# A change to a kernel

A Trainium2 kernel in Tile. Each change is traced through the code before it is run; then its result is given, and at the end why.

## The inputs

From the reference program:

~~~python
D_MODEL = 1024
BATCH = 1
SEQ = 512
DEPTH = 2
CHUNK = 64
RET_HEADS = 4
RET_DK = 128
RET_DV = 256
RET_QK = RET_HEADS * RET_DK
RET_V = RET_HEADS * RET_DV
ROPE_BASE = 10000.0
HG_HEADS = 8
HG_DK = 128
HG_DV = 128
HG_K = HG_HEADS * HG_DK
HG_V = HG_HEADS * HG_DV
HG_BLOCK = 16
SWA_HQ = 16
SWA_HKV = 4
SWA_HD = 64
SWA_Q = SWA_HQ * SWA_HD
SWA_KV = SWA_HKV * SWA_HD
SWA_WINDOW = 128
SWA_WIN_CHUNKS = SWA_WINDOW // CHUNK
D_FF = 2816
N_EXPERTS = 8
TOP_K = 2
D_EXP = 3584
N_DENSE = (DEPTH + 1) // 2
N_MOE = DEPTH // 2
LN_EPS = 1e-5
RMS_EPS = 1e-6
DN_ALPHA = (2.0 * DEPTH) ** 0.25
DN_BETA = (8.0 * DEPTH) ** -0.25
IN_SPLITS = (RET_QK, RET_QK, RET_V, RET_V,
             HG_K, HG_K, HG_V, HG_V,
             SWA_Q, SWA_KV, SWA_KV,
             D_MODEL, D_MODEL, D_MODEL)
N_IN = sum(IN_SPLITS)
kernel_name = "hybrid_retention_hgrn2_swa_moe_deepnorm"
_drawn_inputs = setup_inputs
def setup_inputs(seed: int = 0) -> dict:
    key = jax.random.key(seed)
    ks = jax.random.split(key, 24)
    f32 = jnp.float32
    D = D_MODEL
    def nrm(k, shape, scale):
        return jax.random.normal(k, shape, f32) * scale
    return {
        'x': nrm(ks[0], (BATCH, SEQ, D), 1.0),
        'ln_in_g': 1.0 + nrm(ks[1], (D,), 0.02),
        'ln_in_b': nrm(ks[2], (D,), 0.02),
        'w_in': nrm(ks[3], (DEPTH, D, N_IN), D ** -0.5),
        'ret_w_out': nrm(ks[4], (DEPTH, RET_V, D), DN_BETA * RET_V ** -0.5),
        'hgrn_lower_bounds': 1.0 + nrm(ks[5], (DEPTH, HG_K), 0.5),
        'hgrn_norm_g': 1.0 + nrm(ks[6], (DEPTH, HG_DV), 0.02),
        'hgrn_w_out': nrm(ks[7], (DEPTH, HG_V, D), DN_BETA * HG_V ** -0.5),
        'swa_sinks': nrm(ks[8], (DEPTH, SWA_HQ), 0.5),
        'swa_w_out': nrm(ks[9], (DEPTH, SWA_Q, D), DN_BETA * SWA_Q ** -0.5),
        'w_o': nrm(ks[10], (DEPTH, D, D), DN_BETA * D ** -0.5),
        'ln_mix_g': 1.0 + nrm(ks[11], (DEPTH, D), 0.02),
        'ln_mix_b': nrm(ks[12], (DEPTH, D), 0.02),
        'ffn_w_gate': nrm(ks[13], (N_DENSE, D, D_FF), D ** -0.5),
        'ffn_w_up': nrm(ks[14], (N_DENSE, D, D_FF), D ** -0.5),
        'ffn_w_down': nrm(ks[15], (N_DENSE, D_FF, D), DN_BETA * D_FF ** -0.5),
        'moe_router': nrm(ks[16], (N_MOE, D, N_EXPERTS), D ** -0.5),
        'moe_w_gate': nrm(ks[17], (N_MOE, N_EXPERTS, D, D_EXP), D ** -0.5),
        'moe_w_up': nrm(ks[18], (N_MOE, N_EXPERTS, D, D_EXP), D ** -0.5),
        'moe_w_down': nrm(ks[19], (N_MOE, N_EXPERTS, D_EXP, D), DN_BETA * D_EXP ** -0.5),
        'ln_ffn_g': 1.0 + nrm(ks[20], (DEPTH, D), 0.02),
        'ln_ffn_b': nrm(ks[21], (DEPTH, D), 0.02),
    }
def setup_inputs(seed=0):
    import zlib
    import numpy as np
    out = dict(_drawn_inputs(seed))
    spreads = {}
    factors = {'hgrn_norm_g': 8.0, 'swa_sinks': 8.0}
    for name, (base, spread) in spreads.items():
        noise = np.random.default_rng([zlib.crc32(name.encode()), seed]).standard_normal(out[name].shape)
        drawn = base * np.exp(spread * noise) if base else spread * noise
        out[name] = __import__('jax').numpy.asarray(drawn.astype(out[name].dtype))
    for name, factor in factors.items():
        out[name] = (out[name] * factor).astype(out[name].dtype)
    return out
~~~

## The kernel

This version passes the check below. Parts that the changes do not touch are left out, as marked.

~~~python
import math
from contextlib import ExitStack
import numpy as np
import concourse.bass as bass
import concourse.tile as tile
from concourse import mybir
F32 = mybir.dt.float32
FR = mybir.dt.float32r
BF = mybir.dt.bfloat16
F16 = mybir.dt.float16
I32 = mybir.dt.int32
U8 = mybir.dt.uint8
# ... lines 13 to 15 left out
PSUM = bass.MemoryType.PSUM
DRAM = bass.MemoryType.DRAM
P = 128
D = 1024
S = 512
NJ = S // P
KD = D // P
DEPTH = 2
RH, RDK, RDV = 4, 128, 256
HH = 8
HQ, HKV, HD = 16, 4, 64
GQ = HQ // HKV
DFF = 2816
KF = DFF // P
NE = 8
DEXP = 3584
KE = DEXP // P
LN_EPS = 1e-5
RMS_EPS = 1e-6
ALPHA = (2.0 * DEPTH) ** 0.25
# ... lines 36 to 41 stand in the diff
OFF = np.concatenate([[0], np.cumsum(SPLITS)]).tolist()
RQ, RK, RV, RG, HGQ, HGF, HGI, HGG, SQ, SK, SV, GA, GB, GC = range(14)
def swa_heads():
    return [(gp, i, par) for gp in range(HKV // 2) for i in range(GQ) for par in range(2)]
def col_chunk(w, cols):
    k = w.shape[0] // P
    return w[:, cols].reshape(k, P, len(cols)).transpose(1, 0, 2).reshape(P, -1)
def wide_chunks(w, cols, per):
    k = w.shape[0] // P
    t = w[:, cols].reshape(k // per, per, P, len(cols)).transpose(0, 2, 1, 3)
    return [t[i].reshape(P, -1) for i in range(k // per)]
def r_(a, n):
    return list(range(a, a + n))
def layer_stream(w_in, ret, hg, swa, w_o):
    def cols(part, a, n=128):
        return col_chunk(w_in, r_(OFF[part] + a, n))
    def wide(part, a):
        return wide_chunks(w_in, r_(OFF[part] + a, 512), 2)
    def gated(gate, wy):
        g = [cols(gate, 128 * d) for d in range(KD)]
        y = [col_chunk(wy, r_(128 * d, 128)) for d in range(KD)]
        o = g[:GATE_AHEAD]
        for d in range(KD):
            o.append(y[d])
            o += g[d + GATE_AHEAD:d + GATE_AHEAD + 1]
        return o
    def head(h):
        return [cols(HGF, 128 * h), cols(HGQ, 128 * h)]
    def ret_head(h):
        return [cols(RQ, 128 * h), cols(RK, 128 * h)]
    rows = []
    for gp, i, par in swa_heads():
        rows += r_(64 * ((2 * gp + par) * GQ + i), 64)
    out = wide(HGI, 0)
# ... lines 76 to 83 stand in the diff
    out += gated(GB, hg)
    out += gated(GA, ret)
    for half in range(2):
        out += wide_chunks(w_o, r_(512 * half, 512), 2)
    return np.ascontiguousarray(np.stack(out))
def ffn_stream(wg, wu, wd):
    out = []
    for f in range(KF):
        out.append(col_chunk(wg, r_(128 * f, 128)))
        out.append(col_chunk(wu, r_(128 * f, 128)))
    for half in range(2):
        out += wide_chunks(wd, r_(512 * half, 512), 2)
    return np.ascontiguousarray(np.stack(out))
def moe_gu(wg, wu):
    a = wg.reshape(NE, KD, P, KE, P)
    b = wu.reshape(NE, KD, P, KE, P)
    t = np.stack([a, b], 0)
    return np.ascontiguousarray(t.transpose(1, 4, 0, 3, 2, 5)).reshape(NE, KE, 2, P, KD * P)
def moe_down(wd):
    t = wd.reshape(NE, 4, 7, P, KD, P)
    return np.ascontiguousarray(t.transpose(0, 4, 1, 3, 2, 5)).reshape(NE, KD, 4, P, 7 * P)
def constants():
    c = {}
    c["ident"] = np.eye(P, dtype=np.float32)
    half = RDK // 2
    inv = (1.0 / (np.float32(10000.0) ** np.linspace(0.0, 1.0, half, dtype=np.float32))).astype(np.float32)
    ang = np.arange(S, dtype=np.float32)[None, :] * inv[:, None]
    cs, sn = np.cos(ang).astype(np.float32), np.sin(ang).astype(np.float32)
    c["rot"] = np.stack([np.concatenate([cs, cs], 0), np.concatenate([-sn, sn], 0)], 1)
    t = np.arange(S)[None, :] - np.arange(P)[:, None]
    dec = []
    for h in range(RH):
        lg = math.log(1.0 - 2.0 ** (-5.0 - h))
        dec.append(np.where(t >= 0, np.exp(np.maximum(t, 0) * lg) * RDK ** -0.5, 0.0))
    c["decay"] = np.ascontiguousarray(np.stack(dec, 1)).astype(np.float32)
# ... lines 119 to 126 left out
    c["iota"] = np.ascontiguousarray(np.broadcast_to(np.arange(CAP, dtype=np.float32)[None, :], (P, CAP)))
    e = np.arange(NE, dtype=np.float32)
# ... lines 129 to 132 left out
    c["tok"] = tk
    return c
class Stream:
    def __init__(self, nc, pool, ahead, raws, parts, half):
        self.nc, self.pool, self.ahead, self.raws, self.parts, self.half = nc, pool, ahead, raws, parts, half
# ... lines 138 to 140 left out
    def _prep(self):
        nc = self.nc
        ap = self.todo.pop(0)
        n = ap.shape[-1]
        raw = self.pool.tile([P, 1024], F32, name="raw", bufs=self.raws)
        nc.sync.dma_start(raw[:, :n], ap)
        hi = self.pool.tile([P, 1024], FR, name="whi", bufs=self.parts)
        lo = self.pool.tile([P, 1024], F16 if self.half else FR, name="wlo", bufs=self.parts)
        if self.half:
            nc.scalar.activation(hi[:, :n], raw[:, :n], AF.Copy, scale=WS)
            nc.vector.scalar_tensor_tensor(lo[:, :n], raw[:, :n], WS, hi[:, :n].bitcast(F32),
                                           op0=OP.mult, op1=OP.subtract)
        else:
            nc.scalar.activation(hi[:, :n], raw[:, :n], AF.Copy)
            nc.vector.tensor_tensor(lo[:, :n], raw[:, :n], hi[:, :n].bitcast(F32), OP.subtract)
        self.ready.append((hi, lo))
    def fill(self, n=None):
        while self.todo and len(self.ready) < (n or self.ahead):
            self._prep()
    def take(self, n=1):
        self.fill(n)
        r = [self.ready.pop(0) for _ in range(n)]
# ... lines 163 to 166 left out
def body(tc, A, out, dbg=None):
    nc = tc.nc
    es = ExitStack()
    const = es.enter_context(tc.tile_pool(name="const", bufs=1))
    es_h = ExitStack()
    spool = es_h.enter_context(tc.tile_pool(name="stream", bufs=1))
    hpool = es_h.enter_context(tc.tile_pool(name="hT", bufs=1))
    psM = es.enter_context(tc.tile_pool(name="psM", bufs=4, space=PSUM))
# ... lines 175 to 181 stand in the diff
    def load_const(name, shape, dt=F32):
        t = const.tile(shape, dt, name=name)
        G.dma_start(t, A[name])
# ... lines 185 to 190 stand in the diff
    V.memset(eps_ln, LN_EPS)
    eps_rms = const.tile([P, 1], F32, name="eps_rms")
    V.memset(eps_rms, RMS_EPS)
    zero1 = const.tile([P, 1], F32, name="zero1")
    V.memset(zero1, 0.0)
    def split_evac(ps, hi, lo, src_f32=None):
        SC.activation(hi, ps, AF.Copy)
        V.tensor_tensor(lo, ps, hi.bitcast(F32), OP.subtract)
    def mm3(ps, whi, wlo, xhi, xlo, first, last):
        T.matmul(ps, whi, xhi, start=first, stop=False)
        T.matmul(ps, whi, xlo, start=False, stop=False)
        T.matmul(ps, wlo, xhi, start=False, stop=last)
    hbuf = []
    def ln_tile(pool, j, r, gb, bb, hT, to_out):
        st = pool.tile([P, 2, 6], F32, name="ln_st", bufs=2)
        for q in range(2):
            V.bn_stats(st[:, q], r[:, 512 * q:512 * q + 512])
        mv = pool.tile([P, 4], F32, name="ln_mv", bufs=2)
        V.bn_aggr(mv[:, 0:2], st)
# ... lines 210 to 213 left out
        if to_out is not None:
            SY.dma_start(to_out[j * P:(j + 1) * P], r)
            return
        SC.dma_start(hbuf[0][j * P:(j + 1) * P], r)
        for kk in range(2):
            tp = psM.tile([P, 4, P], F32, name="mx")
            for k in range(4):
                T.transpose(tp[:, k], r[:, (4 * kk + k) * P:(4 * kk + k + 1) * P], ident)
            split_evac(tp, hT[0][:, 4 * kk:4 * kk + 4, j * P:(j + 1) * P],
                       hT[1][:, 4 * kk:4 * kk + 4, j * P:(j + 1) * P])
    def new_hT():
        hi = hpool.tile([P, KD, S], FR, name="hThi")
        lo = hpool.tile([P, KD, S], FR, name="hTlo")
        return hi, lo
    def new_hbuf(n):
        hb = dram.tile([S, D], F32, name=f"hspill{n}")
        hbuf[:] = [hb]
    def proj_f(hT, kn=KD):
        whi, wlo = stream.next()
        ps = psA.tile([P, S], F32, name="acc")
# ... lines 234 to 239 stand in the diff
        pss = []
        for i in range(n):
            ps = psA.tile([P, S], F32, name="acc")
            pss.append(ps)
        for th in range(2):
            tk = slice(256 * th, 256 * th + 256)
            for ps, (whi, wlo) in zip(pss, ws):
                for k in range(KD):
                    sl = slice(k * P, (k + 1) * P)
                    mm3(ps[:, tk], whi[:, sl], wlo[:, sl], hT[0][:, k, tk], hT[1][:, k, tk], k == 0, k == KD - 1)
        return pss
    def proj_t(xT, kn, per, n):
        pss = []
        for j in range(NJ):
            ps = psA.tile([P, n], F32, name="acc")
            pss.append(ps)
        def tile_(j, k, w, q):
            tj = slice(j * P, (j + 1) * P)
            sl = slice(q * n, (q + 1) * n)
            T.matmul(pss[j], xT[0][:, k, tj], w[0][:, sl], start=(k == 0), stop=False)
            T.matmul(pss[j], xT[0][:, k, tj], w[1][:, sl], start=False, stop=False)
            T.matmul(pss[j], xT[1][:, k, tj], w[0][:, sl], start=False, stop=(k == kn - 1))
        nch = kn // per
        last = min(4, nch)
        for c in range(nch - last):
            w = stream.next()
# ... lines 266 to 276 stand in the diff
        SC.dma_start(gb, rows(g_ap))
        bb = pool.tile([P, D], F32, name="ln_b", bufs=1)
        SC.dma_start(bb, rows(b_ap))
        old = hbuf[0]
        rs = []
        for j in range(NJ):
            r = pool.tile([P, D], F32, name="ln_r", bufs=4)
            SC.dma_start(r, old[j * P:(j + 1) * P])
            rs.append(r)
        new_hbuf(nxt)
        for half in range(2):
            pss = proj_t(xT, kn, per, 512)
            for j in range(NJ):
                sl = slice(512 * half, 512 * half + 512)
                V.scalar_tensor_tensor(rs[j][:, sl], rs[j][:, sl], ALPHA, pss[j], op0=OP.mult, op1=OP.add)
        hT = new_hT()
        for j in range(NJ):
            ln_tile(pool, j, rs[j], gb, bb, hT, None)
            if after is not None:
                after(j, hT)
        return hT
    def add_stream(name, n):
        stream.add([A[name][i] for i in range(n)])
    add_stream("w_l0", A["w_l0"].shape[0])
    add_stream("w_ffn", A["w_ffn"].shape[0])
    add_stream("w_l1", A["w_l1"].shape[0])
    hT = new_hT()
    new_hbuf("in")
    with tc.tile_pool(name="ln0", bufs=1) as pool:
        rs = []
        for j in range(NJ):
            r = pool.tile([P, D], F32, name="ln_r", bufs=4)
            SY.dma_start(r, A["x"][j * P:(j + 1) * P])
            rs.append(r)
            if j == 0:
                gb = pool.tile([P, D], F32, name="ln_g", bufs=1)
                SY.dma_start(gb, rows(A["ln_in_g"]))
                bb = pool.tile([P, D], F32, name="ln_b", bufs=1)
                SY.dma_start(bb, rows(A["ln_in_b"]))
# ... lines 316 to 319 left out
    with tc.tile_pool(name="cm", bufs=1) as pool:
        cm = pool.tile([P, NJ, P], F32, name="cm")
        G.dma_start(cm, A["cmask"])
# ... lines 323 to 325 left out
    G.dma_start(hng, A["hgrn_norm_g"].rearrange("l d -> (l d)")[None, :].broadcast_to([P, DEPTH * P])
                .rearrange("p (l d) -> p l d", l=DEPTH))
    sinks = const.tile([P, DEPTH, 2, 2, GQ], F32, name="sinks")
    G.dma_start(sinks.rearrange("p l a b i -> p (l a b i)"), rows(A["sinks"]))
    lbt = const.tile([P, DEPTH, HH], F32, name="lbt")
    G.dma_start(lbt, A["lower"])
    lbs = const.tile([P, 6, HH], F32, name="lbs")
    ad = []
    for i in range(2):
        t = const.tile([P, NJ, P], F32, name=f"adiag{i}")
        V.memset(t, 0.0)
        ad.append(t)
# ... lines 338 to 349 left out
    rt = const.tile([P, KD, 2, NE], FR, name="rt")
    tri = const.tile([P, P], BF, name="tri")
    tok = const.tile([P, NJ, 2], BF, name="tokb")
    with tc.tile_pool(name="rtr", bufs=1) as pool:
        raw = pool.tile([P, KD, NE], F32, name="rraw")
        G.dma_start(raw, A["router"])
        SC.activation(rt[:, :, 0], raw, AF.Copy)
        V.tensor_tensor(rt[:, :, 1], raw, rt[:, :, 0].bitcast(F32), OP.subtract)
        tri32 = pool.tile([P, P], F32, name="tri32")
        G.dma_start(tri32, A["tri"])
        V.tensor_copy(tri, tri32)
        tok32 = pool.tile([P, NJ, 2], F32, name="tok32")
        G.dma_start(tok32, A["tok"])
        V.tensor_copy(tok, tok32)
# ... lines 364 to 367 left out
    def gated_norm(pool, o_j, n, gate_j, width):
        ss = pool.tile([P, 2, NJ], F32, name="ss", bufs=2)
        scr = pool.tile([P, width], F32, name="scr", bufs=1)
        for j in range(n):
            SC.activation(scr, o_j[j], AF.Square, accum_out=ss[:, 0, j:j + 1])
        SC.activation(ss[:, 1, :n], ss[:, 0, :n], AF.Sqrt, bias=eps_rms, scale=1.0 / width)
        V.reciprocal(ss[:, 1, :n], ss[:, 1, :n])
        for j in range(n):
            V.scalar_tensor_tensor(gate_j[j], o_j[j], ss[:, 1, j:j + 1], gate_j[j], op0=OP.mult, op1=OP.mult)
    def to_branch(gate, c0, br, k):
        tp = psM.tile([P, NJ, P], F32, name="mx")
        for j in range(NJ):
# ... lines 380 to 387 stand in the diff
    def ret_qk(pool, hT, rot):
        qk = []
        for which in range(2):
            ps = proj_f(hT)
            sw = pool.tile([P, S], F32, name="sw", bufs=2)
            SC.activation(sw[0:64], ps[64:128], AF.Copy)
            SC.activation(sw[64:128], ps[0:64], AF.Copy)
            t = pool.tile([P, S], F32, name="rqk", bufs=4)
            V.tensor_tensor(t, ps, rot[:, 0], OP.mult)
            G.tensor_tensor(sw, sw, rot[:, 1], OP.mult)
            G.tensor_tensor(t, t, sw, OP.add)
            qk.append(t)
        return qk
    def ret_head(pool, h, qk, v, g, decay):
        hh = h % 2
        q, k = qk
        pt = []
        for i in range(NJ):
            n = S - i * P
            ps = psM.tile([P, S], F32, name="mx")
            T.matmul(ps[:, :n], k[:, i * P:(i + 1) * P], q[:, i * P:], start=True, stop=True)
# ... lines 409 to 423 stand in the diff
        k = pool.tile([P, S], F32, name="hk", bufs=2)
        SC.activation(f, ps, AF.Sigmoid)
        SC.activation(k, ps, AF.Sigmoid, scale=-1.0)
        if layer > 0:
            V.tensor_scalar(f, f, lbs[:, 4, h:h + 1], lbs[:, 3, h:h + 1], op0=OP.mult, op1=OP.add)
            V.tensor_scalar(k, k, lbs[:, 4, h:h + 1], None, op0=OP.mult)
        ps = proj_f(hT)
        q = pool.tile([P, S], F32, name="hq", bufs=3)
# ... lines 432 to 438 stand in the diff
            return t.rearrange("p (b two h) -> p b two h", two=2, h=hw)
        def double(hw):
            nb = S // (2 * hw)
            cv, ev = bl(c, hw), bl(e, hw)
            G.tensor_tensor(ev[:, :, 0], ev[:, :, 0],
                            cv[:, :, 1, hw - 1:hw].broadcast_to([P, nb, hw]), OP.mult)
# ... lines 445 to 447 left out
        SC.activation(e1[:, :, 0], c1[:, :, 1], AF.Copy)
        G.memset(e1[:, :, 1], 1.0)
# ... lines 450 to 457 left out
        qd = pool.tile([P, S], F32, name="hqd", bufs=2)
        kd = pool.tile([P, S], F32, name="hkd", bufs=2)
        qdv, kdv = bl(qd, 16), bl(kd, 16)
        V.tensor_tensor(qdv[:, :, 0], qv[:, :, 0], rv[:, :, 0], OP.mult)
        V.tensor_tensor(qdv[:, :, 1], qv[:, :, 1], cv[:, :, 1], OP.mult)
        G.tensor_tensor(kdv[:, :, 0], kv[:, :, 0], ev[:, :, 0], OP.mult)
        V.tensor_tensor(kdv[:, :, 1], kv[:, :, 1], rv[:, :, 1], OP.mult)
        ql, kl = {}, {}
        for hw in (32, 64, 128, 256):
            double(hw // 2)
            nb = S // (2 * hw)
            ql[hw] = pool.tile([P, nb, hw], F32, name=f"ql{hw}", bufs=2)
# ... lines 470 to 475 stand in the diff
            T.matmul(pd[:, j], kd[:, j * P:(j + 1) * P], qd[:, j * P:(j + 1) * P], start=True, stop=True)
        V.copy_predicated(a, cmask, pd)
        pl = psM.tile([P, 2, NJ, 64], F32, name="mx")
        for j in range(NJ):
            T.matmul(pl[0:64, 0, j], kl[32][:, 2 * j:2 * j + 2].rearrange("p a b -> p (a b)"),
                     ql[32][:, 2 * j:2 * j + 2].rearrange("p a b -> p (a b)"), start=True, stop=True)
            T.matmul(pl[0:64, 1, j], kl[64][:, j], ql[64][:, j], start=True, stop=True)
        SC.activation(a[0:32, :, 32:64], pl[0:32, 0, :, 0:32], AF.Copy)
        SC.activation(a[64:96, :, 96:128], pl[32:64, 0, :, 32:64], AF.Copy)
        SC.activation(a[0:64, :, 64:128], pl[0:64, 1], AF.Copy)
        px = psM.tile([P, 2, 256], F32, name="mx")
        for i in range(2):
            T.matmul(px[:, i], kl[256][:, 0, i * P:(i + 1) * P], ql[256][:, 0], start=True, stop=True)
        ax = pool.tile([P, 2, 256], F32, name="ax", bufs=1)
        SC.activation(ax, px, AF.Copy)
        py = psM.tile([P, 2, P], F32, name="mx")
        for i in range(2):
# ... lines 493 to 498 stand in the diff
            if j % 2:
                terms.append((ay[:, j // 2], j - 1))
            if j >= 2:
                terms += [(ax[:, i, (j - 2) * P:(j - 1) * P], i) for i in range(2)]
# ... lines 503 to 529 stand in the diff
        for half in range(2):
# ... lines 531 to 539 stand in the diff
        khi, klo = [], []
        lo_, hi_ = slice(0, 64), slice(64, 128)
        for c in range(2):
            ps = proj_f(hT)
            for rp in (lo_, hi_):
                kh = pool.tile([P, S], FR, name="skh", bufs=4)
                kl = pool.tile([P, S], FR, name="skl", bufs=4)
                for dst in (lo_, hi_):
                    SC.activation(kh[dst], ps[rp], AF.Copy)
                for dst in (lo_, hi_):
                    V.tensor_tensor(kl[dst], ps[rp], kh[rp].bitcast(F32), OP.subtract)
                khi.append(kh)
                klo.append(kl)
        v = pool.tile([P, NJ, 256], F32, name="sv", bufs=1)
        for j, ps in enumerate(proj_t(hT, KD, 4, 256)):
            SC.activation(v[:, j], ps, AF.Copy)
        def scores(g, j, q):
            w0 = P if j == 0 else 0
            nw = 256 - w0
            s = pool.tile([P, GQ, 256], F32, name="ssb", bufs=3)
            kw = slice((j - 1) * P + w0, (j + 1) * P)
            for ii in range(2):
                ps = psM.tile([P, 2, 256], F32, name="mx")
                for i2 in range(2):
                    qj = q[:, 2 * ii + i2, j * P:(j + 1) * P]
                    T.matmul(ps[:, i2, w0:], qj, khi[g][:, kw], start=True, stop=False)
                    T.matmul(ps[:, i2, w0:], qj, klo[g][:, kw], start=False, stop=True)
                V.tensor_tensor(s[:, 2 * ii:2 * ii + 2, w0:], ps[:, :, w0:],
                                wmask[:, None, w0:].broadcast_to([P, 2, nw]), OP.add)
            st = pool.tile([P, 4, GQ], F32, name="sst", bufs=5)
            sk = sinks[:, layer, g // 2, g % 2]
            V.tensor_reduce(st[:, 0], s[:, :, w0:], AX.X, OP.max)
            V.scalar_tensor_tensor(st[:, 0], st[:, 0], HD ** -0.5, sk, op0=OP.mult, op1=OP.max)
            V.tensor_scalar(st[:, 1], st[:, 0], -1.0, None, op0=OP.mult)
            V.tensor_tensor(st[:, 2], sk, st[:, 0], OP.subtract)
            SC.activation(st[:, 2], st[:, 2], AF.Exp)
            for i in range(GQ):
                SC.activation(s[:, i, w0:], s[:, i, w0:], AF.Exp, bias=st[:, 1, i:i + 1], scale=HD ** -0.5,
                              accum_out=st[:, 3, i:i + 1])
            V.tensor_tensor(st[:, 3], st[:, 3], st[:, 2], OP.add)
# ... lines 580 to 588 stand in the diff
                tp = psM.tile([P, GQ, P], F32, name="mx")
                for i in range(GQ):
# ... lines 591 to 603 stand in the diff
                ps = proj_f(hT)
                for i, own, oth in ((2 * a, lo_, hi_), (2 * a + 1, hi_, lo_)):
# ... lines 606 to 625 stand in the diff
            if first:
                V.tensor_tensor(mg[d], ps, sg, OP.mult)
            else:
                V.tensor_tensor(sg, ps, sg, OP.mult)
                if fin is None:
                    G.tensor_tensor(mg[d], mg[d], sg, OP.add)
                else:
                    G.tensor_tensor(sg, mg[d], sg, OP.add)
                    SC.activation(fin[0][:, d], sg, AF.Copy)
                    V.tensor_tensor(fin[1][:, d], sg, fin[0][:, d].bitcast(F32), OP.subtract)
            if d + GATE_AHEAD < KD:
                gate()
    def pair(pool, name):
        hi = pool.tile([P, KD, S], FR, name=name + "hi", bufs=1)
        lo = pool.tile([P, KD, S], FR, name=name + "lo", bufs=1)
        return hi, lo
    def mixers(layer, hT, g_ap, b_ap, after=None):
        def pool_(name, side=None, waits="tile"):
            es_ = ExitStack()
            return es_, es_.enter_context(tc.tile_pool(name=name, bufs=1, reuse_waits=waits, side=side))
        e_bp, bp = pool_("mixb")
        e_tok, tok = pool_("tok", "right")
        v0 = token_major(tok, "tokv", hT, AF.Copy)
# ... lines 649 to 658 stand in the diff
        for d in range(KD):
# ... lines 660 to 685 stand in the diff
        e_ln, pool = pool_("lnp")
# ... lines 687 to 692 stand in the diff
            hi = pool.tile([P, KF, S], FR, name="hidhi")
            lo = pool.tile([P, KF, S], FR, name="hidlo")
            with tc.tile_pool(name="lnf", bufs=1, reuse_waits="tile") as lp:
                first = proj_f_halves(hT, 4)
                for f in range(KF):
                    pg = first.pop(0) if first else proj_f(hT)
                    t = lp.tile([P, S], F32, name="fg", bufs=2)
                    SC.activation(t, pg, AF.Silu)
                    pu = first.pop(0) if first else proj_f(hT)
                    V.tensor_tensor(t, pu, t, OP.mult)
                    SC.activation(hi[:, f], t, AF.Copy)
                    V.tensor_tensor(lo[:, f], t, hi[:, f].bitcast(F32), OP.subtract)
                return out_ln(lp, (hi, lo), KF, 2, g_ap, b_ap, "f")
    def overflow(pool, e, hT, ovd, acc):
        ow = pool.tile([P, NJ], F32, name="ow")
        SY.dma_start(ow, ovd[bass.ds(e, 1)].rearrange("o p j -> (o p) j"))
        def weight(ap, n):
            raw = pool.tile([P, 1024], F32, name="oraw")
            SY.dma_start(raw[:, :n], ap.rearrange("o p c -> (o p) c"))
            hi = pool.tile([P, 1024], FR, name="ohi")
            SC.activation(hi[:, :n], raw[:, :n], AF.Copy)
            lo = pool.tile([P, 1024], FR, name="olo")
            V.tensor_tensor(lo[:, :n], raw[:, :n], hi[:, :n].bitcast(F32), OP.subtract)
            return hi, lo
        half = KE // 4
        for part in range(4):
            hhi = pool.tile([P, half, S], FR, name="ohhi")
            hlo = pool.tile([P, half, S], FR, name="ohlo")
            for f in range(half):
                pss = []
                for q in range(2):
                    hi, lo = weight(A["w_gu"][bass.ds(e, 1), half * part + f, q], KD * P)
                    ps = psA.tile([P, S], F32, name="acc")
                    for k in range(KD):
                        sl = slice(k * P, (k + 1) * P)
                        mm3(ps, hi[:, sl], lo[:, sl], hT[0][:, k], hT[1][:, k], k == 0, k == KD - 1)
                    pss.append(ps)
                t = pool.tile([P, S], F32, name="ot")
                SC.activation(t, pss[0], AF.Silu)
                V.tensor_tensor(t, pss[1], t, OP.mult)
                SC.activation(hhi[:, f], t, AF.Copy)
                V.tensor_tensor(hlo[:, f], t, hhi[:, f].bitcast(F32), OP.subtract)
            for d in range(KD):
                ps = psA.tile([P, S], F32, name="acc")
                hi, lo = weight(A["w_dn"][bass.ds(e, 1), d, part], half * P)
                for f in range(half):
                    sl = slice(f * P, (f + 1) * P)
                    mm3(ps, hi[:, sl], lo[:, sl], hhi[:, f], hlo[:, f], f == 0, f == half - 1)
                t = pool.tile([P, S], F32, name="ot")
                SC.activation(t, ps, AF.Copy)
                tp = psM.tile([P, NJ, P], F32, name="mx")
                for j in range(NJ):
                    T.transpose(tp[:, j], t[:, j * P:(j + 1) * P], ident)
# ... lines 746 to 749 left out
    def route(j, hT):
        if j == 0:
            t = psM.tile([P, NJ, NE], F32, name="mx")
            route_ps.append(t)
        pl = route_ps[0][:, j]
        tj = slice(j * P, (j + 1) * P)
        for k in range(KD):
            mm3(pl, hT[0][:, k, tj], hT[1][:, k, tj], rt[:, k, 0], rt[:, k, 1], k == 0, k == KD - 1)
    def moe(hT, g_ap, b_ap):
        with tc.tile_pool(name="route", bufs=1, side="right") as mp, ExitStack() as psg_:
# ... lines 760 to 762 left out
            SC.activation(lg, route_ps[0], AF.Copy)
            dump("logits", lg)
# ... lines 765 to 783 left out
            pr = psM.tile([P, NJ, NE], F32, name="mx")
            for j in range(NJ):
                for i in range(j + 1):
                    T.matmul(pr[:, j], tri if i == j else ones, selb[:, i], start=(i == 0), stop=(i == j))
            rank = mp.tile([P, NJ, NE], F32, name="rank")
            SC.activation(rank, pr, AF.Copy)
            def gather(e):
                xg = mp.tile([P, KD, 2, CAP], FR, name="xg", bufs=2)
                xh = mp.tile([P, KD, CAP], F16, name="xh", bufs=2)
# ... lines 793 to 796 left out
                for b0, bn in blocks:
                    pi = psM.tile([P, 2], F32, name="mx")
                    for j in range(NJ):
                        T.matmul(pi[:bn], o1[:, j, b0:b0 + bn], tok[:, j], start=(j == 0), stop=(j == NJ - 1))
# ... lines 801 to 805 left out
                    G.indirect_dma_start(out=xt[:bn], out_offset=None, in_=hsrc[:, :],
                                         in_offset=bass.IndirectOffsetOnAxis(ap=ix[:bn, :1], axis=0))
                    for kk in range(2):
                        tp = psM.tile([P, 4, P], F32, name="mx")
                        for k in range(4):
                            T.transpose(tp[:, k, :bn], xt[:bn, (4 * kk + k) * P:(4 * kk + k + 1) * P],
                                        ident[:bn, :bn])
                        x0 = xg[:, 4 * kk:4 * kk + 4, 0, b0:b0 + bn]
                        SC.activation(x0, tp[:, :, :bn], AF.Copy, scale=XS)
                        V.scalar_tensor_tensor(xg[:, 4 * kk:4 * kk + 4, 1, b0:b0 + bn], tp[:, :, :bn], XS,
                                               x0.bitcast(F32), op0=OP.mult, op1=OP.subtract)
                        G.tensor_copy(xh[:, 4 * kk:4 * kk + 4, b0:b0 + bn],
# ... lines 818 to 820 left out
            dump("xg", xg[0][:, :, 0].bitcast(F32))
# ... lines 822 to 851 left out
            pc = psM.tile([P, NE], F32, name="mx")
            for j in range(NJ):
                T.matmul(pc, ones, selb[:, j], start=(j == 0), stop=(j == NJ - 1))
# ... lines 855 to 867 left out
            for j in range(NJ):
                SC.dma_start(acc[:, j], hsrc[j * P:(j + 1) * P])
                SC.activation(acc[:, j], acc[:, j], AF.Copy, scale=ALPHA)
            n_more = nc.values_load(nxi[0:1, 0:1], min_val=0, max_val=NE,
                                    skip_runtime_bounds_check_because="a comparison times the number of experts")
            with tc.tile_pool(name="over", bufs=1) as op_:
# ... lines 874 to 877 left out
            es_acc.close()
            es_h.close()
            e_st = ExitStack()
            stream = Stream(nc, e_st.enter_context(tc.tile_pool(name="stream2", bufs=1)), 3, 6, 4, True)
            for e in range(NE):
                stream.add([A["w_gu"][e, f, q] for f in range(KE) for q in range(2)])
                stream.add([A["w_dn"][e, d, c] for d in range(KD) for c in range(4)])
            stream.fill()
            psG = psg_.enter_context(tc.tile_pool(name="psG", bufs=2, space=PSUM))
            bp_ = ExitStack()
            bp = bp_.enter_context(tc.tile_pool(name="experts", bufs=1, reuse_waits="tile"))
            def flat(ps):
                return ps[:, :2 * CAP].rearrange("p (a c) -> p a c", a=2)
            def accumulate(jobs, n):
                for ps, w, x, first, last in jobs:
                    for k in range(n):
                        T.matmul(ps, w[0][:, k * P:(k + 1) * P], x(k)[0], start=(first and k == 0), stop=False)
                for ps, w, x, first, last in jobs:
                    for k in range(n):
                        T.matmul(ps[:, 0], w[1][:, k * P:(k + 1) * P], x(k)[1], start=False,
                                 stop=(last and k == n - 1))
            def expert(e, xs, nxt):
                xg, xh = xs
                hid = []
                for f in range(KE):
                    ps = psG.tile([P, 2, 512], F32, name="gu", bufs=2)
                    ws = stream.take(2)
                    accumulate([(flat(ps[:, q]), ws[q], lambda k: (xg[:, k], xh[:, k]), True, True)
                                for q in range(2)], KD)
                    t = bp.tile([P, 2, CAP], F32, name="gt", bufs=2)
                    SC.activation(t, ps[:, :, CAP:2 * CAP], AF.Copy)
                    V.tensor_tensor(t, ps[:, :, :CAP], t, OP.add)
                    s = bp.tile([P, CAP], F32, name="gs", bufs=2)
                    SC.activation(s, t[:, 0], AF.Silu, scale=1.0 / (WS * XS))
                    G.tensor_tensor(s, s, t[:, 1], OP.mult)
                    hd = bp.tile([P, 2, CAP], FR, name="hd", bufs=KE + 6)
                    SC.activation(hd[:, 0], s, AF.Copy, scale=1.0 / WS)
                    V.scalar_tensor_tensor(hd[:, 1], s, 1.0 / WS, hd[:, 0].bitcast(F32),
                                           op0=OP.mult, op1=OP.subtract)
                    hh = bp.tile([P, CAP], F16, name="hh", bufs=KE + 6)
                    G.tensor_copy(hh, hd[:, 0].bitcast(F32))
                    hid.append((hd, hh))
                    if f == KE // 2 and nxt is not None:
                        nxt.append(gather(e + 1))
                yt = bp.tile([P, KD, CAP], F32, name="yt", bufs=1)
                for d in range(KD):
                    ps = psM.tile([P, 512], F32, name="mx")
# ... lines 925 to 929 left out
                    SC.activation(yt[:, d], pv[:, 1], AF.Copy, scale=1.0 / (WS * XS))
                    V.scalar_tensor_tensor(yt[:, d], pv[:, 0], 1.0 / (WS * XS), yt[:, d], op0=OP.mult, op1=OP.add)
                for b0, bn in blocks:
                    ys = bp.tile([P, D], F32, name="ys", bufs=2)
                    for kk in range(2):
                        tp = psM.tile([P, 4, P], F32, name="mx")
                        for k in range(4):
                            T.transpose(tp[:bn, k], yt[:, 4 * kk + k, b0:b0 + bn], ident)
# ... lines 938 to 968 left out
    hT = mixers(0, hT, A["ln_mix_g"][0], A["ln_mix_b"][0])
    dump("hT_m0", hT[0].bitcast(F32))
    if stages >= 2:
        hT = dense_ffn(hT, A["ln_ffn_g"][0], A["ln_ffn_b"][0])
        dump("hT_f0", hT[0].bitcast(F32))
    if stages >= 3:
        hT = mixers(1, hT, A["ln_mix_g"][1], A["ln_mix_b"][1], route if stages >= 4 else None)
# ... lines 976 to 1010 left out
~~~

## The check

Each version is built for the chip and then run in the instruction-level simulator with its race detector on. The run must end, and the outputs must be finite and agree with the reference within bounds. A version can fail by a data race, a semaphore race, a deadlock, NaN or inf, wrong values, a read of memory that it has not written, or a refusal by the build. The simulator fills memory that was never written with NaN and refuses most reads of bytes that still belong to an earlier tile. Tile gives a tile its slot at its first write; tiles of one tag take their slots in the order in which the code first writes them, while other ready work may be reordered; a deadlock over slots is found when the kernel is built.

## Change 1, to the kernel above

~~~diff
--- before.py
+++ after.py
@@ -36,6 +36,7 @@
 CAP = 160
 NEG = -1e30
 GATE_AHEAD = 2
+LAT_H = 13.0
 WS = 4096.0
 XS = 1.0 / 64.0
 SPLITS = (512, 512, 1024, 1024, 1024, 1024, 1024, 1024, 1024, 256, 256, 1024, 1024, 1024)
@@ -76,8 +77,10 @@
     out += [cols(SK, 128 * c) for c in range(2)]
     out += wide_chunks(w_in, r_(OFF[SV], 256), 4)
     out += [cols(SQ, 128 * c) for c in range(8)]
-    out += head(0) + wide(HGG, 0) + head(1) + head(2) + wide(HGI, 512) + head(3)
-    out += head(4) + wide(HGG, 512) + head(5) + head(6) + head(7)
+    out += wide(HGG, 0) + head(0) + head(1) + wide(HGI, 512)
+    for h in range(2, HH):
+        out += head(h)
+    out += wide(HGG, 512)
     out += gated(GC, swa[rows])
     for half in range(2):
         out += wide(RV, 512 * half) + ret_head(2 * half) + wide(RG, 512 * half) + ret_head(2 * half + 1)
@@ -175,7 +178,7 @@
     dram = es.enter_context(tc.tile_pool(name="dram", bufs=1, space=DRAM))
     es_acc = ExitStack()
     psA = es_acc.enter_context(tc.tile_pool(name="psA", bufs=4, space=PSUM))
-    V, SC, G, T, SY = nc.vector, nc.scalar, nc.gpsimd, nc.tensor, nc.sync
+    V, SC, G, SY = nc.vector, nc.scalar, nc.gpsimd, nc.sync
     def dump(name, ap):
         if dbg is not None and name in dbg:
             G.dma_start(dbg[name], ap)
@@ -185,6 +188,43 @@
         return t
     ident = load_const("ident", [P, P])
     stream = Stream(nc, spool, 2, 3, 4, False)
+    es.enter_context(tc.manual_schedule(engines={mybir.EngineType.PE}))
+    class PE:
+        clock = 0.0
+        @classmethod
+        def matmul(cls, out_, lhsT, rhs, start, stop):
+            n = 1
+            for d in rhs.shape[1:]:
+                n *= d
+            t = n / 2400.0
+            if rhs.dtype == F32:
+                t *= 4
+            elif rhs.dtype == FR:
+                t = max(t, 0.107)
+            cls.clock += max(t, 0.03)
+            nc.tensor.matmul(out_, lhsT, rhs, start=start, stop=stop)
+        @classmethod
+        def transpose(cls, out_, in_, idn):
+            cls.clock += 0.107
+            nc.tensor.transpose(out_, in_, idn)
+    T = PE
+    later = []
+    def soon(after, fn, *a):
+        later.append((PE.clock + after, fn, a))
+    def tick(budget=4.0):
+        end = PE.clock + budget
+        while PE.clock < end:
+            for i, (t, fn, a) in enumerate(later):
+                if t <= PE.clock:
+                    later.pop(i)
+                    fn(*a)
+                    break
+            else:
+                return
+    def flush():
+        while later:
+            _, fn, a = later.pop(0)
+            fn(*a)
     def rows(ap):
         return ap[None, :].broadcast_to([P, ap.shape[-1]])
     eps_ln = const.tile([P, 1], F32, name="eps_ln")
@@ -234,6 +274,7 @@
         for k in range(kn):
             sl = slice(k * P, (k + 1) * P)
             mm3(ps, whi[:, sl], wlo[:, sl], hT[0][:, k], hT[1][:, k], k == 0, k == kn - 1)
+        tick()
         return ps
     def proj_f_halves(hT, n):
         ws = stream.take(n)
@@ -266,11 +307,13 @@
             for j in range(NJ):
                 for q in range(per):
                     tile_(j, c * per + q, w, q)
+            tick()
         ws = stream.take(last)
         for j in range(NJ):
             for i, w in enumerate(ws):
                 for q in range(per):
                     tile_(j, (nch - last + i) * per + q, w, q)
+            tick()
         return pss
     def out_ln(pool, xT, kn, per, g_ap, b_ap, nxt, after=None):
         gb = pool.tile([P, D], F32, name="ln_g", bufs=1)
@@ -380,8 +423,9 @@
             T.transpose(tp[:, j], gate[:, j, c0:c0 + P], ident)
         tf = tp.rearrange("p a b -> p (a b)")
         split_evac(tf, br[0][:, k], br[1][:, k])
-    def token_major(tok, name, hT, func):
-        t = tok.tile([P, NJ, 512], F32, name=name, bufs=2)
+    def token_major(tok, name, hT, func, t=None):
+        if t is None:
+            t = tok.tile([P, NJ, 512], F32, name=name, bufs=2)
         for j, ps in enumerate(proj_t(hT, KD, 2, 512)):
             SC.activation(t[:, j], ps, func)
         return t
@@ -409,15 +453,17 @@
             p = pool.tile([P, n], F32, name=f"rp{i}", bufs=1)
             V.tensor_tensor(p, ps[:, :n], decay[:, h, :n], OP.mult)
             pt.append(p)
-        os_ = []
-        for jj in range(2):
-            ps = psM.tile([P, 2, RDV], F32, name="mx")
-            for j in (2 * jj, 2 * jj + 1):
-                for i in range(j + 1):
-                    T.matmul(ps[:, j % 2], pt[i][:, (j - i) * P:(j - i + 1) * P],
-                             v[:, i, hh * RDV:(hh + 1) * RDV], start=(i == 0), stop=(i == j))
-                os_.append(ps[:, j % 2])
-        gated_norm(pool, os_, NJ, [g[:, j, hh * RDV:(hh + 1) * RDV] for j in range(NJ)], RDV)
+        def values():
+            os_ = []
+            for jj in range(2):
+                ps = psM.tile([P, 2, RDV], F32, name="mx")
+                for j in (2 * jj, 2 * jj + 1):
+                    for i in range(j + 1):
+                        T.matmul(ps[:, j % 2], pt[i][:, (j - i) * P:(j - i + 1) * P],
+                                 v[:, i, hh * RDV:(hh + 1) * RDV], start=(i == 0), stop=(i == j))
+                    os_.append(ps[:, j % 2])
+            gated_norm(pool, os_, NJ, [g[:, j, hh * RDV:(hh + 1) * RDV] for j in range(NJ)], RDV)
+        soon(3.5, values)
     def hgrn_in(pool, layer, h, hT):
         ps = proj_f(hT)
         f = pool.tile([P, S], F32, name="hf", bufs=3)
@@ -432,7 +478,6 @@
         SC.activation(q, ps, AF.Copy)
         return f, k, q
     def hgrn_head(pool, h, fkq, v, g):
-        hh = h % 4
         c, k, q = fkq
         e = pool.tile([P, S], F32, name="he", bufs=2)
         def bl(t, hw):
@@ -470,6 +515,9 @@
             kl[hw] = pool.tile([P, nb, hw], F32, name=f"kl{hw}", bufs=2)
             V.tensor_tensor(ql[hw], bl(q, hw)[:, :, 1], bl(c, hw)[:, :, 1], OP.mult)
             G.tensor_tensor(kl[hw], bl(k, hw)[:, :, 0], bl(e, hw)[:, :, 0], OP.mult)
+        soon(LAT_H, hgrn_scores, pool, h, qd, kd, ql, kl, v, g)
+    def hgrn_scores(pool, h, qd, kd, ql, kl, v, g):
+        hh = h % 4
         a = ad[h % 2]
         pd = psM.tile([P, NJ, P], F32, name="mx")
         for j in range(NJ):
@@ -493,6 +541,8 @@
             T.matmul(py[:, i], kl[128][:, i], ql[128][:, i], start=True, stop=True)
         ay = pool.tile([P, 2, P], F32, name="ay", bufs=1)
         SC.activation(ay, py, AF.Copy)
+        soon(2.5, hgrn_values, pool, hh, a, ax, ay, v, g)
+    def hgrn_values(pool, hh, a, ax, ay, v, g):
         po = psM.tile([P, NJ, P], F32, name="mx")
         for j in range(NJ):
             terms = [(a[:, j], j)]
@@ -503,27 +553,23 @@
             for n, (l, i) in enumerate(terms):
                 T.matmul(po[:, j], l, v[:, i, hh * P:(hh + 1) * P], start=(n == 0), stop=(n == len(terms) - 1))
         gated_norm(pool, [po[:, j] for j in range(NJ)], NJ, [g[:, j, hh * P:(hh + 1) * P] for j in range(NJ)], P)
-    def hgrn_gate(tok, layer, hT):
-        g = token_major(tok, "tokg", hT, AF.Silu)
+    def hgrn_gate(tok, layer, hT, g=None):
+        g = token_major(tok, "tokg", hT, AF.Silu, g)
         for j in range(NJ):
             gv = g[:, j].rearrange("p (a d) -> p a d", a=4)
             G.tensor_tensor(gv, gv, hng[:, layer:layer + 1].broadcast_to([P, 4, P]), OP.mult)
         return g
-    def hgrn(pool, tok, layer, hT, v0):
-        vs, gs = [v0, None], [None, None]
-        def finish(h, x):
-            hgrn_head(pool, h, x, vs[h // 4], gs[h // 4])
+    def hgrn(pool, tok, layer, hT, v0, g0):
+        vs, gs = [v0, None], [g0, None]
         if layer > 0:
             lower_bounds()
-        for grp in range(2):
-            x = hgrn_in(pool, layer, 4 * grp, hT)
-            gs[grp] = hgrn_gate(tok, layer, hT)
-            finish(4 * grp, x)
-            for i in (1, 2):
-                finish(4 * grp + i, hgrn_in(pool, layer, 4 * grp + i, hT))
-            if grp == 0:
+        for h in range(HH):
+            if h == 2:
                 vs[1] = token_major(tok, "tokv", hT, AF.Copy)
-            finish(4 * grp + 3, hgrn_in(pool, layer, 4 * grp + 3, hT))
+            if h == HH // 2:
+                gs[1] = tok.tile([P, NJ, 512], F32, name="tokg", bufs=2)
+            hgrn_head(pool, h, hgrn_in(pool, layer, h, hT), vs[h // 4], gs[h // 4])
+        hgrn_gate(tok, layer, hT, gs[1])
         return gs
     def retention(pool, tok, hT, rot, decay):
         gs = []
@@ -531,9 +577,9 @@
             v = token_major(tok, "tokv", hT, AF.Copy)
             qk = ret_qk(pool, hT, rot)
             g = token_major(tok, "tokg", hT, AF.Silu)
-            ret_head(pool, 2 * half, qk, v, g, decay)
+            soon(0.0, ret_head, pool, 2 * half, qk, v, g, decay)
             qk = ret_qk(pool, hT, rot)
-            ret_head(pool, 2 * half + 1, qk, v, g, decay)
+            soon(4.5, ret_head, pool, 2 * half + 1, qk, v, g, decay)
             gs.append(g)
         return gs
     def swa(pool, layer, hT, br):
@@ -580,9 +626,7 @@
             V.reciprocal(st[:, 3], st[:, 3])
             G.tensor_tensor(s[:, :, w0:], s[:, :, w0:], st[:, 3, :, None].broadcast_to([P, GQ, nw]), OP.mult)
             return s
-        def values(g, j, s):
-            gp, par = divmod(g, 2)
-            rp = slice(64 * par, 64 * par + 64)
+        def turn(g, j, s):
             us = [1] if j == 0 else [0, 1]
             pts = []
             for u in us:
@@ -591,13 +635,18 @@
                     T.transpose(tp[:, i], s[:, i, u * P:(u + 1) * P], ident)
                 pt = pool.tile([P, GQ, P], F32, name="spt", bufs=2)
                 SC.activation(pt, tp, AF.Copy)
-                pts.append(pt)
+                pts.append((u, pt))
+            soon(1.5, values, g, j, pts)
+        def values(g, j, pts):
+            gp, par = divmod(g, 2)
+            rp = slice(64 * par, 64 * par + 64)
             po = psM.tile([P, GQ, P], F32, name="mx")
-            for u, pt in zip(us, pts):
-                T.matmul(po[rp], v[:, j - 1 + u, 64 * g:64 * g + 64], pt, start=(u == us[0]), stop=(u == 1))
+            for u, pt in pts:
+                T.matmul(po[rp], v[:, j - 1 + u, 64 * g:64 * g + 64], pt, start=(u == pts[0][0]), stop=(u == 1))
             split_evac(po[rp], br[0][rp, gp * GQ:(gp + 1) * GQ, j * P:(j + 1) * P],
                        br[1][rp, gp * GQ:(gp + 1) * GQ, j * P:(j + 1) * P])
-        units = []
+        def unit(g, j, q):
+            soon(8.0, turn, g, j, scores(g, j, q))
         for g in range(HKV):
             q = pool.tile([P, GQ, S], FR, name="sqt", bufs=2)
             for a in range(2):
@@ -606,20 +655,19 @@
                     SC.activation(q[own, i], ps[own], AF.Copy)
                     V.tensor_tensor(q[oth, i], ps[own], q[own, i].bitcast(F32), OP.subtract)
             for j in range(NJ):
-                units.append((g, j, scores(g, j, q)))
-                if len(units) > 2:
-                    values(*units.pop(0))
-        while units:
-            values(*units.pop(0))
-    def gate_merge(pool, hT, br, mg, first, fin):
+                soon(1.5, unit, g, j, q)
+    def gate_merge(pool, hT, br, mg, first, fin, tasks=()):
         sgs = []
         def gate():
             ps = proj_f(hT)
             sg = pool.tile([P, S], F32, name="sg", bufs=GATE_AHEAD + 1)
             SC.activation(sg, ps, AF.Sigmoid)
             sgs.append(sg)
-        for _ in range(GATE_AHEAD):
+        tasks = list(tasks)
+        for i in range(GATE_AHEAD):
             gate()
+            for _ in range((len(tasks) + GATE_AHEAD - 1 - i) // (GATE_AHEAD - i)):
+                tasks.pop(0)()
         for d in range(KD):
             ps = proj_f(br)
             sg = sgs[d]
@@ -649,10 +697,12 @@
         e_swa, pool = pool_("swa")
         br = pair(bp, "br")
         swa(pool, layer, hT, br)
-        dump(f"swa{layer}", br[0].bitcast(F32))
+        g0 = hgrn_gate(tok, layer, hT)
+        flush()
         e_swa.close()
         e_hgr, pool = pool_("hgr")
-        gs = hgrn(pool, tok, layer, hT, v0)
+        gs = hgrn(pool, tok, layer, hT, v0, g0)
+        flush()
         e_hgr.close()
         e_mg, mgp = pool_("mgp")
         mg = []
@@ -660,26 +710,26 @@
             t = mgp.tile([P, S], F32, name=f"mg{d}")
             mg.append(t)
         gate_merge(bp, hT, br, mg, True, None)
+        dump(f"swa{layer}", br[0].bitcast(F32))
         br = pair(bp, "br")
         for h in range(HH):
-            to_branch(gs[h // 4], (h % 4) * P, br, h)
-        dump(f"hgrn{layer}", br[0].bitcast(F32))
+            soon(1.0 + 4 * h, to_branch, gs[h // 4], (h % 4) * P, br, h)
         e_ret, pool = pool_("ret")
         rot = pool.tile([P, 2, S], F32, name="rot")
         G.dma_start(rot, A["rot"])
         decay = pool.tile([P, RH, S], F32, name="decay")
         G.dma_start(decay, A["decay"])
         gs = retention(pool, tok, hT, rot, decay)
+        gate_merge(bp, hT, br, mg, False, None)
+        dump(f"hgrn{layer}", br[0].bitcast(F32))
+        br = pair(bp, "br")
+        flush()
         e_ret.close()
-        gate_merge(bp, hT, br, mg, False, None)
-        br = pair(bp, "br")
-        for k in range(KD):
-            to_branch(gs[k // 4], (k % 4) * P, br, k)
-        dump(f"ret{layer}", br[0].bitcast(F32))
-        e_tok.close()
+        tasks = [lambda k=k: to_branch(gs[k // 4], (k % 4) * P, br, k) for k in range(KD)]
         e_fin, fp = pool_("fin", "right")
         fin = pair(fp, "fin")
-        gate_merge(bp, hT, br, mg, False, fin)
+        gate_merge(bp, hT, br, mg, False, fin, tasks)
+        dump(f"ret{layer}", br[0].bitcast(F32))
         dump(f"mg{layer}", fin[0].bitcast(F32))
         e_mg.close()
         e_bp.close()
@@ -687,6 +737,7 @@
         hT = out_ln(pool, fin, KD, 2, g_ap, b_ap, f"m{layer}", after)
         e_ln.close()
         e_fin.close()
+        e_tok.close()
         return hT
     def dense_ffn(hT, g_ap, b_ap):
         with tc.tile_pool(name="ffn", bufs=1, reuse_waits="tile") as pool:
~~~

### Trace

1. Hunks in diff order.
- `LAT_H = 13.0` is added.
- The stream order of HGG, HGI and heads changes.
- `T` becomes class `PE`, which keeps a modelled clock. `manual_schedule` is entered for PE. `soon`, `tick` and `flush` are added.
- `tick()` is added in `proj_f` and twice in `proj_t`.
- `token_major` accepts a given tile.
- Retention values are deferred by 3.5.
- HGRN is split into head, scores and values.
- `hgrn` allocates `gs[1]` early and fills it after the loop.
- `ret_head` is deferred.
- SWA is split into `unit`, `turn` and `values`, touching tags `ssb`, `spt` and PSUM `mx`.
- `gate_merge` takes tasks.
- `mixers` is reordered, and `e_tok` closes last.

2. Stream order. The code takes, in turn:
- HGI 0, then SK, SV and eight SQ;
- `g0 = hgrn_gate(...)`, which is HGG 0;
- heads 0 and 1;
- at `h == 2` the `tokv` projection, HGI 512;
- heads 2 to 7;
- `hgrn_gate(tok, layer, hT, gs[1])`, HGG 512;
- GC.

The packing is `wide(HGG, 0) + head(0) + head(1) + wide(HGI, 512)`, heads 2 to 7, then `wide(HGG, 512)`. They agree. Retention still takes RV, head, RG, head, then GB, then GA. Closed.

3. Clock model. A `proj_f` over 8 chunks makes 24 matmuls with 512-column float32r rhs, each 512/2400 = 0.2133, so 5.12 in all. `tick` runs the first list entry that is due until 4.0 has passed. No deferred function visible here calls `proj_f` or `proj_t`, so `tick` does not nest and no weights are taken out of turn.

4. SWA, group 0. Let C be the clock after its two projections. Four calls `soon(1.5, unit, g, j, q)` are due at C+1.5. The first `proj_f` of group 1 ends at C+5.12, and its tick runs all four units. Each makes 8 matmuls at 0.107 = 0.856, since 256/2400 is 0.1067 and the floor is 0.107. They end at C+5.976, 6.832, 7.688 and 8.544. `soon(8.0, turn, g, j, scores(g, j, q))` evaluates `scores` first, so the turns are due at C+13.976, 14.832, 15.688 and 16.544.

5. Does the fourth unit already lock up? `ssb` has `bufs=3`, so unit 3's `s` needs `s` of unit 0 to be released by turn 0. Unit 3 has two `mx` tiles (ii = 0, 1) waiting on the Vector adds. Two of the four `mx` slots remain. Turn 0 (j = 0, `us = [1]`) needs one. The next projections use `psA`, whose evacuations into `q` do not depend on `ssb`; group 1's `q` is the second of two `sqt` slots. Turn 0 can run, `s` is released, and unit 3 completes. Closed by `bufs=4` of `psM`.

6. Group 1's second `proj_f` ends at C+8.544+5.12 = C+13.664. No turn is due (the first is due at 13.976). Group 1's four units are appended, due at C+15.164. Group 2's first `proj_f` ends at C+18.784, and its tick runs to C+22.784. The list is now turn 0, turn 1, turn 2, turn 3, unit(1,0), and so on, all due.
- Turn 0: 4 transposes, clock 19.212; appends `values` for (0,0), due 20.712, at the list's end.
- Turn 1: 8 transposes, clock 20.068.
- Turn 2: clock 20.924. `values(0,0)` is due, but the scan `for i, (t, fn, a) in enumerate(later)` meets turn 3 first.
- Turn 3: clock 21.78.
- unit(1,0): 22.636; unit(1,1): 23.492; the tick ends.

So every transpose of turns 1 to 3 precedes the matmuls of `values(0,0,...)` in the code.

7. Do the slots allow that order? `pt = pool.tile([P, GQ, P], F32, name="spt", bufs=2)` is written once per `u`. Turn 0 makes p0 from tpA. Turn 1 makes p1 from tp1a and p2 from tp1b. Turn 2 makes two, turn 3 makes two. p0's only reader is `T.matmul(po[rp], v[...], pt, ...)` in `values(0,0)`.
- p0 and p1 fill both `spt` slots; tpA and tp1a are released.
- p2 needs p0's slot, so tp1b stays unread and holds an `mx` slot.
- p3 and p4 come after p2 in the tag, so tp2a and tp2b stay held.
- p5 likewise, so tp3a stays held.
- Held: tp1b, tp2a, tp2b, tp3a = 4, all of `psM` (`bufs=4`).
- tp3b has no slot for its first write.

`values(0,0)` lies behind tp3b on the manually ordered PE.

8. Could the matmuls of `values(0,0)` be moved ahead? Its output `po = psM.tile([P, GQ, P], F32, name="mx")` is itself an `mx` tile, written in the code after tp3b. Tiles of one tag get their first write in code order, so even a freely reordered PE could not place it earlier. The cycle is tp3b → slot of tp1b → p2 → slot of p0 → `values(0,0)` → after tp3b. The former code avoided this: each `values` made its transposes and consumed `pts` at once, at most two `spt` tiles live.

9. Does the clock margin hold? The nearest threshold for turn 0 is 13.664 against 13.976. Had turn 0 run there, turns 1 to 3 would still be consecutive at 18.784. Its `values` would then be appended behind turns 1 to 3 as well. Turn 1, 2 and 3 make six `spt` tiles, so the cycle would remain. The clock is plain Python arithmetic, the same in every build.

10. HGRN gate. At `h == 4`, `gs[1]` is created but unwritten. Head 4's scores are due 13 after its projections. Each later head adds at least 10.24, and scores (about 3.0) and values (about 2.1) add more. Scores of head 4 thus run by head 6's first `proj_f`, and values 2.5 later run in head 6 or 7. `gated_norm` there reads `gate_j[j]`, a slice of `gs[1]`, before `hgrn_gate(tok, layer, hT, gs[1])` writes it, and the later `SC.activation(t[:, j], ps, func)` overwrites the product. This is a second fault: an unwritten read, with head 4's output lost.

11. Retention. `soon(0.0, ret_head, ...)` follows the write of `g`. `values` is deferred by 3.5, and `rp{i}` has `bufs=1`. The next `ret_head` follows two `proj_f` calls (10.24) and a 4.5 delay, so the first values come before it. The `to_branch` tasks are due at 1 to 29 after GC's merge. Retention's first `token_major` and two `proj_f` calls exceed that, so `br` is written before GB's merge. Closed.

12. Ranking. The gate fault of step 10 would show as an unwritten read or lost values, but only in a running kernel. The cycle of steps 6 to 8 lies in layer 0's SWA and is over slots, so it is found when the kernel is built, on every schedule. The forecast is a deadlock on `mx` and `spt`.

Verdict before the run: it deadlocks (chance of passing: 3 in 100).

### Result

The version deadlocked.

~~~text
DeadlockException: Deadlock detected!
Tile spt_893 (needed by I-894, InstActivation from kernel.py::637) is waiting for a slot of tag 'spt' (without tag= or offset=, a tile's tag is its name) of pool 'swa' (bufs=2); all of that tag's slots are held by spt_879, spt_886.
Tile whi_1144 (needed by I-1146, InstActivation from kernel.py::157) is waiting for a slot of tag 'whi' (without tag= or offset=, a tile's tag is its name) of pool 'stream' (bufs=4); all of that tag's slots are held by whi_1078, whi_809, whi_845, whi_981.
Tile raw_1300 (needed by I-1301, InstDMACopy from kernel.py::149) is waiting for a slot of tag 'raw' (without tag= or offset=, a tile's tag is its name) of pool 'stream' (bufs=3); all of that tag's slots are held by raw_1142, raw_1288, raw_1294.
Tile mx_916 (needed by I-917, InstMatmult from kernel.py::209) is waiting for a slot of tag 'mx' (without tag= or offset=, a tile's tag is its name) of pool 'psM' (bufs=4); all of that tag's slots are held by mx_888, mx_895, mx_902, mx_909.
If the tiles on a line above must be live at the same time, raise bufs= for their tag or give some of them another tag.
  line 1058, in kernel: with tile.TileContext(nc) as tc:
~~~

## Trying a fix

Steps 6 to 8 found it: spt_893 is turn 1's second tile, spt_879 and spt_886 fill bufs=2, and mx_888, mx_895, mx_902, mx_909 block mx_916. Each turn must first settle older values; unit needs the same bound for ssb, and step 10's gate must precede head 4.

~~~diff
--- before.py
+++ after.py
@@ -80,6 +80,7 @@
     out += wide(HGG, 0) + head(0) + head(1) + wide(HGI, 512)
     for h in range(2, HH):
+        if h == HH // 2:
+            out += wide(HGG, 512)
         out += head(h)
-    out += wide(HGG, 512)
     out += gated(GC, swa[rows])
     for half in range(2):
@@ -568,7 +569,6 @@
                 vs[1] = token_major(tok, "tokv", hT, AF.Copy)
             if h == HH // 2:
-                gs[1] = tok.tile([P, NJ, 512], F32, name="tokg", bufs=2)
+                gs[1] = hgrn_gate(tok, layer, hT)
             hgrn_head(pool, h, hgrn_in(pool, layer, h, hT), vs[h // 4], gs[h // 4])
-        hgrn_gate(tok, layer, hT, gs[1])
         return gs
     def retention(pool, tok, hT, rot, decay):
@@ -627,5 +627,13 @@
             G.tensor_tensor(s[:, :, w0:], s[:, :, w0:], st[:, 3, :, None].broadcast_to([P, GQ, nw]), OP.mult)
             return s
-        def turn(g, j, s):
+        live, held = [], []
+        def settle():
+            if held:
+                values(*held.pop())
+        def turn():
+            if not live:
+                return
+            settle()
+            g, j, s = live.pop(0)
             us = [1] if j == 0 else [0, 1]
             pts = []
@@ -637,5 +645,6 @@
                 SC.activation(pt, tp, AF.Copy)
                 pts.append((u, pt))
-            soon(1.5, values, g, j, pts)
+            held.append((g, j, pts))
+            soon(1.5, settle)
         def values(g, j, pts):
             gp, par = divmod(g, 2)
@@ -647,5 +656,8 @@
                        br[1][rp, gp * GQ:(gp + 1) * GQ, j * P:(j + 1) * P])
         def unit(g, j, q):
-            soon(8.0, turn, g, j, scores(g, j, q))
+            if len(live) > 2:
+                turn()
+            live.append((g, j, scores(g, j, q)))
+            soon(8.0, turn)
         for g in range(HKV):
             q = pool.tile([P, GQ, S], FR, name="sqt", bufs=2)
~~~

At most two spt tiles and three ssb tiles now await the PE, with no added space. Without the ssb bound, six units could outrun their turns and fill mx. The HGG 512 weights and their projection both move before head 4, so gs[1] is written before gated_norm reads it. Surplus queued turns only run early or do nothing. The main risk is another slot cycle in left-out code, since the whole PE order is now manual. Chance of passing: 66 in 100.

The patched version passed the check.

The run confirms that the patched version builds and agrees with the reference; it was not run on a chip. The patch cures the fault. It gives up some of the delays: turns in a row settle before 1.5 has passed, and a fourth waiting unit forces a turn before 8.0. It also gives up the HGG 512 projection behind head 7. The `ssb` bound and the gate's move were not run alone, so neither is proven.

## Why change 1 failed

The rule is the check's own text: tiles of one tag are first written in code order. `manual_schedule`, to judge by its name and its argument, also keeps the PE in the order in which the code emits its work; by step 8 the cycle stands on the tag order alone. Under either order, a reader that frees a slot must come before every instruction of that order that cannot go on until the slot is free, directly or through other tiles. A write on another engine may be emitted before the reader and wait, as unit 3's `s` does in step 5. Before the change, each `values` made its transposes and consumed them at once, so this held for `spt`.

On a chip. The build stops while the instructions are being ordered, so no program exists and nothing reaches a chip.

The trace in hindsight. The forecast was right, and steps 6 to 8 decided it. One slip, in a hypothetical: step 9 says turns 1 to 3 would "still be consecutive at 18.784". Had turn 0 run after C+13.664, its 0.428 would move that tick to 19.212; the order is unchanged. The result settles step 5's doubt, since the build got past unit 3. Step 10's second fault was never run by itself, but the code supports it: `gs[1]` was made without a write while head 4's values read it. The patched version lacks it, because `gs[1] = hgrn_gate(tok, layer, hT)` stands before head 4.

To carry over. When a producer and its consumer are split into deferred tasks, on an engine held in code order or with outputs that share a tag, list the order in which the queue emits them. Then count how many tiles are produced before the first consumer, against the slots of all the tags in the chain. Here seven transposed tiles come before `values(0,0)`, against two `spt` slots and four `mx` slots, and the consumer's own `po` needs an `mx` slot too.
